# Modulated attention layer followed by an mLSTM layer over 256 tokens

A Trainium2 kernel in raw Bass, and a series of changes to it. Each change is traced through the code, then its result is given.

The kernel keeps the 256 x 2048 activations in `stream` and runs an attention layer in four head groups, then an mLSTM layer in eight heads, each with a modulated norm in front and a gated output. Sync streams weight granules into five `raw` slots; ScalarE makes `w_hi`, Vector makes `w_lo`, and TensorE forms each weight product from three matmuls of high and low parts. The semaphores `raw_in`, `hi_ready`, `lo_ready` and `granule_used` count granules through that ring. Modulation tiles pass through four `ada_raw` slots into the two halves of `ada_acc`, are summed by TensorE into a `mix` bank and evacuated. Each engine runs its own program of steps and tasks, and only counted semaphore waits order the engines against each other.

## The inputs

The reference program's inputs, by name, type and shape:

~~~text
x: float32 [1, 256, 2048]
c: float32 [1, 2048]
norm_w: float32 [2, 2048]
ada_w: float32 [2, 2048, 6144]
ada_b: float32 [2, 6144]
att_w_in: float32 [1, 2048, 8192]
att_q_norm: float32 [1, 128]
att_k_norm: float32 [1, 128]
att_w_out: float32 [1, 2048, 2048]
mlstm_w_in: float32 [1, 2048, 16400]
mlstm_gate_b: float32 [1, 16]
mlstm_conv_w: float32 [1, 4, 4096]
mlstm_norm_w: float32 [1, 4096]
mlstm_w_out: float32 [1, 4096, 2048]
~~~

## The kernel

This version passes the check below. Parts that the changes do not touch are left out, as marked.

~~~python
from contextlib import ExitStack
import concourse.bass as bass
from concourse import mybir
ALU = mybir.AluOpType
ACT = mybir.ActivationFunctionType
AX = mybir.AxisListType
F32 = mybir.dt.float32
F32R = mybir.dt.float32r
BF16 = mybir.dt.bfloat16
P = 128
D = 2048
SEQ = 256
NT = SEQ // P
KT = D // P
EPS = 1e-6
H0, HD = 16, 128
G0 = 4
HG = H0 // G0
H1, DK, DV = 8, 256, 512
QK1 = H1 * DK
VW1 = H1 * DV
TAPS = 4
SCALE0 = float(HD) ** -0.5
SCALE1 = float(DK) ** -0.5
MASKED = -1e36
NC = 512
KG = 2
UNIT = KT // KG
BODY = 5 * UNIT
HEAD = 4 * UNIT
LEAD = 5
NG0 = HEAD + (G0 - 1) * BODY + UNIT
NG = NG0 + HEAD + (H1 - 1) * BODY + UNIT
ADA_SLOTS = 4
CHUNKS = D // NC
C_ID, C_TRI, C_MASK, C_COS, C_SIN = 0, P, 3 * P, 4 * P, 4 * P + NT * HD
C_ALL = 4 * P + 2 * NT * HD
def build(nc, x, c, norm_w, ada_w, ada_b, att_w_in, att_q_norm, att_k_norm, att_w_out,
# ... lines 39 to 48 left out
    with ctx:
        def sb(name, shape, dt=F32):
            return ctx.enter_context(nc.sbuf_tensor(name, shape, dt))
# ... lines 52 to 84 left out
        work = sb("work", [P, 9728 + 4 * (SEQ + 3)])
        def part(a, n, pat=None, **kw):
            v = work[:, a:a + n]
            return v.rearrange(pat, **kw) if pat else v
# ... lines 89 to 151 left out
        BC_BANK = (0, 1, 3)
        proj = [[ctx.enter_context(nc.psum_tensor(f"proj{a}{t}", [P, NC], F32)) for t in range(NT)]
                for a in range(2)]
        mix = [ctx.enter_context(nc.psum_tensor(f"mix{i}", [P, NC], F32)) for i in range(4)]
        def sem(name):
            return ctx.enter_context(nc.semaphore(name))
# ... lines 158 to 197 left out
        raw_in = [ctx.enter_context(nc.semaphore(f"raw_in{i}")) for i in range(LEAD)]
        ada_in = [ctx.enter_context(nc.semaphore(f"ada_in{i}")) for i in range(ADA_SLOTS)]
        def wait(eng, sem, value):
            if not isinstance(value, int) or value > 0:
                eng.wait_ge(sem, value)
        def number(it, c):
            return it * BODY + c
        def fills(it, c):
            return it * (BODY // LEAD) + (c // LEAD + 1)
        MOD, GATE = 0, 1
        ADA_LOOP = 4 * KT
        ADA_GATE0 = ADA_LOOP + (G0 - 2) * 2 * KT
        ADA_GATE1 = ADA_GATE0 + 2 * KT
        def ada_at(count, span):
            at = {}
            for a in range(count):
                at.setdefault(a * span // count, []).append(a)
            return at
        AT_LOOP, AT_GATE0, AT_GATE1 = ada_at(2 * KT, 35), ada_at(2 * KT, 32), ada_at(2 * KT, 27)
        MIXED = 3 * UNIT
        def head0(i):
            if i >= MIXED:
                return 3, i - MIXED
            block, j = i // 6, i % 6
            return (j // 2, 2 * block + j % 2) if block == 3 else (j % 3, 2 * block + j // 3)
        H_STEPS = (2, 3)
        LO_STEPS = (5, 6, 8, 9, 10, 12)
        def mixed_at(b, a):
            steps = LO_STEPS if b else range(KT - 6, KT)
            return [i for j, i in enumerate(range(6 * b - 1, 6 * b + 5)) if steps[j] == a and 0 <= i < MIXED]
        SUM_LOOP = [(18, 3), (36, 3)]
        SUM_GATE0 = [(18, 3), (19, 2), (36, 3), (37, 2)]
        SUM_GATE1 = [(16, 3), (17, 3), (28, 0), (29, 1)]
        def load_raw(sp, it, c, src, tiles=KG):
            wait(sp, lo_ready, number(it, c) - LEAD + 1)
            sp.dma_start(raw[:, c % LEAD, :].rearrange("p (t n) -> p t n", t=tiles), src
                         ).then_inc(raw_in[c % LEAD], 16)
        def load_in0(sp, g, it, c, i):
            u, t0 = i // UNIT, KG * (i % UNIT)
            load_raw(sp, it, c, w_in0[:, t0:t0 + KG, bass.ds(u * D + g * NC, NC)])
        def load_in1(sp, h, it, c, i):
            u, t0 = i // UNIT, KG * (i % UNIT)
            if u == 0:
                half, t0 = i // 4, 2 * KG * (i % 4)
                load_raw(sp, it, c, w_in1[:, t0:t0 + 2 * KG, bass.ds(h * DK + half * QK1, DK)], 2 * KG)
            else:
                load_raw(sp, it, c, w_in1[:, t0:t0 + KG, bass.ds(2 * QK1 + (u - 1) * VW1 + h * DV, NC)])
        def load_out(sp, w, g, it, c, q):
            t0 = KG * (q % 2)
            load_raw(sp, it, c, w[:, bass.ds(g * 4 + t0, KG), (q // 2) * NC:(q // 2 + 1) * NC])
        def load_ada(sp, layer, kind, b, it, first, a):
            n = first + a
            cols = [slice(0, 2), bass.ds(b * NC, NC)] if kind == MOD else [slice(2, 3), bass.ds(b * 2 * NC, 2 * NC)]
            if a % KT == 0:
                wait(sp, ada_tile, it * (2 * KT) + (n - KT + 1))
                bias = ada_bias[0:1] if kind == MOD else ada_bias[0:1].rearrange("p s n -> p (s n)")
                sp.dma_start(bias, ada_rows[layer:layer + 1, cols[0], cols[1]]).then_inc(ada_bias_in, 16)
            wait(sp, ada_tile, it * (2 * KT) + (n - ADA_SLOTS + 1))
            dst = ada_raw[:, n % ADA_SLOTS]
            if kind == GATE:
                dst = dst.rearrange("p s n -> p (s n)")
            sp.dma_start(dst, ada[layer][:, a % KT, cols[0], cols[1]]).then_inc(ada_in[n % ADA_SLOTS], 16)
        def sp_group0(sp, it, ada_granule, at):
            for i in range(BODY):
                if i < HEAD:
                    load_in0(sp, it + 1, it, HEAD + i, i)
                else:
                    load_out(sp, w_out0, it, it, HEAD + i, i - HEAD)
                for a in at.get(i - LEAD, []):
                    ada_granule(a)
        def sp_group1(sp, it):
            for i in range(BODY):
                if i < HEAD:
                    load_in1(sp, it + 1, it, NG0 + HEAD + i, i)
                else:
                    load_out(sp, w_out1, it, it, NG0 + HEAD + i, i - HEAD)
        def sp_program(sp):
            sp.dma_start(const[:], consts[:, 0:C_COS]).then_inc(consts_in, 16)
            sp.dma_start(rows_c, c[0].rearrange("(t p) -> t p", p=P)).then_inc(rows_in, 16)
            sp.dma_start(rows_n, norm_w.rearrange("l (t p) -> (l t) p", p=P)).then_inc(rows_in, 16)
            sp.dma_start(rows_v, mlstm_norm_w[0].rearrange("(t p) -> t p", p=P)).then_inc(rows_in, 16)
            sp.dma_start(conv_rows, mlstm_conv_w[0]).then_inc(rows_in, 16)
            sp.wait_ge(bias_zeroed, 1)
            def mixed_granule(i):
                u, r = head0(i)
                load_in0(sp, 0, 0, i, u * UNIT + r)
            for b in range(4):
                for a in range(KT):
                    load_ada(sp, 0, MOD, b, 0, b * KT, a)
                    if b == 0 and a == 4:
                        sp.dma_start(stream[:], x_v).then_inc(x_in, 16)
                    for i in mixed_at(b, a + 1):
                        mixed_granule(i)
                if b == 0:
                    sp.dma_start(trig, consts[:, C_COS:C_ALL].rearrange("p (s t d) -> p s t d", s=2, t=NT)
                                 ).then_inc(norms_in, 16)
                    for i, w in enumerate((att_q_norm, att_k_norm)):
                        sp.dma_start(qk_norm[:, i, :], w[0:1, :].to_broadcast([P, HD])).then_inc(norms_in, 16)
            mixed_granule(MIXED - 1)
            for i in range(MIXED, HEAD):
                load_in0(sp, 0, 0, i, i)
            sp.dma_start(gate_b[:], mlstm_gate_b[0:1, :].to_broadcast([P, 2 * H1])).then_inc(gates_in, 16)
            sp.dma_start(gate_w[:], w_in1[:, :, 2 * QK1 + 3 * VW1:]).then_inc(gates_in, 16)
            with sp.Fori(0, G0 - 2) as it:
                sp_group0(sp, it, lambda a: load_ada(sp, 1, MOD, it * 2 + a // KT, it, ADA_LOOP, a), AT_LOOP)
            sp_group0(sp, G0 - 2, lambda a: load_ada(sp, 0, GATE, a // KT, 0, ADA_GATE0, a), AT_GATE0)
            base = HEAD + (G0 - 1) * BODY
            for q in range(UNIT):
                load_out(sp, w_out0, G0 - 1, 0, base + q, q)
            sp.wait_ge(ada_tile, ADA_GATE1)
            for q in range(CHUNKS):
                sp.dma_start(ada_raw[:, q], x_v[:, :, q * NC:(q + 1) * NC]).then_inc(x_again, 16)
            for i in range(HEAD):
                load_in1(sp, 0, 0, NG0 + i, i)
                for a in AT_GATE1.get(i - LEAD, []):
                    if a == 0:
                        sp.wait_ge(x1_chunk, CHUNKS)
# ... lines 315 to 318 left out
            base = NG0 + HEAD + (H1 - 1) * BODY
            for q in range(UNIT):
                load_out(sp, w_out1, H1 - 1, 0, base + q, q)
            for q in range(CHUNKS):
# ... lines 323 to 326 left out
        def hi(act, it, c):
            act.wait_ge(raw_in[c % LEAD], fills(it, c) * 16)
            wait(act, granule_used, number(it, c) - LEAD + 1)
            act.activation(w_hi[:, c % LEAD, :], raw[:, c % LEAD, :], ACT.Copy).then_inc(hi_ready, 1)
        def norm_act(act, layer):
            for q in range(CHUNKS):
                if layer == 0:
                    act.wait_ge(x_in, 16)
                else:
                    act.wait_ge(x1_chunk, q + 1)
                for t in range(NT):
                    act.activation(xn[:, t, q * NC:(q + 1) * NC], stream[:, t, q * NC:(q + 1) * NC],
                                   ACT.Square, accum_out=xsq[:, t, q:q + 1]).then_inc(xsq_ready, 1)
            act.wait_ge(xrs_step, 2 * (layer + 1))
            for q in range(CHUNKS):
                act.activation(xn[:, 0, q * NC:(q + 1) * NC], stream[:, 0, q * NC:(q + 1) * NC],
                               ACT.Copy, scale=xrs[:, 0:1]).then_inc(xn_act, 1)
        def turn_bank(layer, q):
            return mix[q % 4] if layer else mix[3 - q % 2]
        def h_make(act, layer, q):
            act.wait_ge(mod_out, q // 2 + 1 if layer == 0 else 2 * CHUNKS)
            act.wait_ge(ht_done, UNIT * layer + q + 1)
            wait(act, h_ready, UNIT * layer + q - 1)
            for k in range(2):
                kt = 2 * q + k
                ps = turn_bank(layer, q)[:, k * SEQ:(k + 1) * SEQ]
                act.activation(h_hi[:, kt, :], ps, ACT.Identity, scale=scale_c[:, layer, kt:kt + 1],
                               bias=shift_c[:, layer, kt:kt + 1])
                act.activation(h_full[:, q % 2, k * SEQ:(k + 1) * SEQ], ps, ACT.Identity,
                               scale=scale_c[:, layer, kt:kt + 1],
                               bias=shift_c[:, layer, kt:kt + 1]).then_inc(h_act, 1)
        def q_evac(act, g, end):
            wait(act, s0_done, g)
            qk_evac(act, g, 0, end)
        def qk_evac(act, g, u, end):
# ... lines 362 to 370 left out
            op.then_inc(in_evac, 1)
        def copy_evac(act, u, end, dst, func=ACT.Copy, banks=None):
            act.wait_ge(granule_used, end)
            for t in range(NT):
                op = act.activation(dst[:, t, :], (banks or proj[u % 2])[t][:], func)
            op.then_inc(in_evac, 1)
        def qkT_evac(act, g):
            act.wait_ge(qkt_done, g + 1)
            for h in range(HG):
                op = act.activation(qkT[:, h].rearrange("p s t -> p (s t)"), mix[h][:], ACT.Copy)
            op.then_inc(qkT_ready, 1)
        def exp0(act, g):
            act.wait_ge(max_step, 2 * g + 2)
            for h in range(HG):
                for t in range(NT):
                    a, b = (0, P) if t == 0 else (P, 3 * P)
                    i = t * HG + h
                    op = act.activation(p0[:, h, a:b], mix[h][:, a:b], ACT.Exp, scale=q_scale[:, i:i + 1],
                                        bias=neg_max[:, i:i + 1], accum_out=row_sum[:, i:i + 1])
            op.then_inc(p0_ready, 1)
        def pT0_evac(act, g):
            act.wait_ge(pt0_done, g + 1)
            for h in range(HG):
                op = act.activation(pT0[:, h, :], mix[h][:, 0:3 * P], ACT.Copy)
            op.then_inc(pT0_ready, 1)
        def y_hi_act(act, n, scales=None, y_hi=y_hi):
            act.wait_ge(yt_done, n + 1)
            for f in range(4):
                op = act.activation(y_hi[:, f, :], mix[2 + f // 2][:, (f % 2) * SEQ:(f % 2 + 1) * SEQ], ACT.Copy,
                                    **({} if scales is None else {"scale": vnorm_c[:, bass.ds(scales * 4 + f, 1)]}))
            op.then_inc(y_hi_ready, 1)
        def gate_evac(act, bank, b):
            act.wait_ge(gate_summed, b + 1)
            act.activation(gate[:, (b % CHUNKS) * NC:(b % CHUNKS + 1) * NC], mix[bank][:], ACT.Copy
                           ).then_inc(gate_out, 1)
        def act_group0(act, g, it, base):
            def end(u):
                return number(it, base + UNIT * (u + 1))
            tasks = {7: [lambda: q_evac(act, g, end(0))],
                     15: [lambda: qk_evac(act, g, 1, end(1))],
# ... lines 411 to 415 left out
        def conv_in(act, h, end):
            act.wait_ge(granule_used, end)
            for b in range(2):
                op = act.activation(qk_pad[:, 2 * b:2 * b + 2, TAPS - 1:],
                                    proj[0][b][:].rearrange("p (j t) -> p j t", j=2), ACT.Copy)
            op.then_inc(in_evac, 1)
        def silu_qk(act, h):
            act.wait_ge(conv_step, 16 * h + 16)
            act.activation(cv.rearrange("p j t -> p (j t)"), cv.rearrange("p j t -> p (j t)"), ACT.Silu
                           ).then_inc(qk1_ready, 1)
# ... lines 426 to 434 left out
        def pT1_evac(act, h):
            act.wait_ge(pt1_done, h + 1)
            act.activation(pT1, mix[1][:, 0:3 * P], ACT.Copy).then_inc(pT1_ready, 1)
        def squares1(act, h):
            act.wait_ge(pv1_done, h + 1)
            for t in range(NT):
                op = act.activation(y1[:, t, :], mix[2 + t][:], ACT.Square, accum_out=ss1[:, t:t + 1])
            op.then_inc(sq1_ready, 1)
        def bc_evac(act, heads):
            for h in heads:
                act.wait_ge(bc_done, h + 1)
                act.activation(a_bc[:, h, :], mix[BC_BANK[h % 3]][:, 0:3 * P], ACT.Copy).then_inc(bc_ready, 1)
        def act_group1(act, h, it, base):
            def end(u):
                return number(it, base + UNIT * (u + 1))
            return {7: [lambda: conv_in(act, h, end(0))],
                    12: [lambda: silu_qk(act, h)],
                    14: [lambda: decay1(act, h)],
# ... lines 453 to 457 left out
        def run(eng, prepare, it, base, n, tasks, start=0):
            for i in range(start, n):
                prepare(eng, it, base + i + LEAD)
                for task in tasks.get(i, []):
                    task()
        def merged(*tables):
            out = {}
            for t in tables:
                for i, tasks in t.items():
                    out.setdefault(i, []).extend(tasks)
            return out
        def gate_tasks(fn, places, b0):
            return {p: [lambda j=j, bank=bank: fn(bank, b0 + j)] for j, (p, bank) in enumerate(places)}
        def act_program(act):
            act.wait_ge(consts_in, 16)
# ... lines 473 to 477 left out
            for b in range(4):
                for i in range(5):
                    hi(act, 0, 6 * b + i)
                h_make(act, 0, 2 * b)
                h_make(act, 0, 2 * b + 1)
                hi(act, 0, 6 * b + 5)
            ends = {19: lambda: q_evac(act, 0, 20), 21: lambda: qk_evac(act, 0, 1, 22),
                    23: lambda: copy_evac(act, 2, 24, v0, banks=mix)}
            for i in range(19, MIXED):
                hi(act, 0, i + LEAD)
                if i in ends:
                    ends[i]()
            z_copy = lambda end: copy_evac(act, 3, end, z0.rearrange("p t h d -> p t (h d)"), ACT.Silu)
            run(act, hi, 0, 0, HEAD, {
                25: [lambda: qkT_evac(act, 0)], 27: [lambda: exp0(act, 0)], 30: [lambda: pT0_evac(act, 0)],
                31: [lambda: z_copy(HEAD)]}, MIXED)
            act.wait_ge(gates_in, 32)
            act.activation(gate_hi[:], gate_w[:], ACT.Copy).then_inc(gate_hi_ready, 1)
            with act.Fori(0, G0 - 2) as it:
                run(act, hi, it, HEAD, BODY, merged(
                    {1: [lambda: y_hi_act(act, it)]}, act_group0(act, it + 1, it, HEAD)))
            it = G0 - 2
            run(act, hi, it, HEAD, BODY, merged(
                {1: [lambda: y_hi_act(act, it)], 34: [lambda: y_hi_act(act, G0 - 1, None, y_hi_last)]},
                act_group0(act, G0 - 1, it, HEAD),
                gate_tasks(lambda bank, b: gate_evac(act, bank, b), SUM_GATE0, 0)))
            run(act, hi, 0, HEAD + (G0 - 1) * BODY, UNIT, {})
            norm_act(act, 1)
            for q in range(UNIT):
                h_make(act, 1, q)
            run(act, hi, 0, NG0, HEAD, merged(
                {8: [lambda: gates_exp(act)], 9: [lambda: gates_ln(act)],
                 11: [lambda: floor_exp(act), lambda: bc_evac(act, (0, 1, 2))],
                 12: [lambda: bc_evac(act, (3, 4, 5))], 13: [lambda: bc_evac(act, (6, 7))]},
                act_group1(act, 0, 0, NG0),
                gate_tasks(lambda bank, b: gate_evac(act, bank, b), SUM_GATE1, CHUNKS)))
            with act.Fori(0, H1 - 2) as it:
                run(act, hi, it, NG0 + HEAD, BODY, merged(
                    {1: [lambda: y_hi_act(act, it + G0, it)]}, act_group1(act, it + 1, it, NG0 + HEAD)))
            it = H1 - 2
            run(act, hi, it, NG0 + HEAD, BODY, merged(
                {1: [lambda: y_hi_act(act, it + G0, it)],
                 34: [lambda: y_hi_act(act, G0 + H1 - 1, H1 - 1, y_hi_last)]},
                act_group1(act, H1 - 1, it, NG0 + HEAD)))
            run(act, hi, 0, NG0 + HEAD + (H1 - 1) * BODY, UNIT - LEAD, {})
        def lo(dve, it, c):
            dve.wait_ge(hi_ready, number(it, c) + 1)
            dve.tensor_tensor(w_lo[:, c % LEAD, :], raw[:, c % LEAD, :], w_hi[:, c % LEAD, :].bitcast(F32),
                              ALU.subtract).then_inc(lo_ready, 1)
        def take_ada(dve, it, first, a):
            n = first + a
            dve.wait_ge(ada_in[n % ADA_SLOTS], it * (2 * KT // ADA_SLOTS * 16) + (n // ADA_SLOTS + 1) * 16)
            t, flat = a % KT, "p s n -> p (s n)"
            w, sum_ = ada_raw[:, n % ADA_SLOTS].rearrange(flat), ada_acc[:, a // KT % 2].rearrange(flat)
            if t:
                dve.wait_ge(ada_tile, it * (2 * KT) + n)
                other = sum_
            else:
                if first >= ADA_GATE1:
                    dve.wait_ge(gate_summed, 2 * (a // KT + 1))
                else:
                    wait(dve, ada_summed, it * 2 + (n // KT - 1))
                dve.wait_ge(ada_bias_in, it * 32 + (n // KT + 1) * 16)
                other = ada_bias[:].rearrange(flat)
            dve.scalar_tensor_tensor(out=sum_, in0=w, scalar=cond[:, t:t + 1], in1=other,
                                     op0=ALU.mult, op1=ALU.add).then_inc(ada_tile, 1)
        def ada_tasks(dve, it, first, at):
            return {i: [lambda a=a: take_ada(dve, it, first, a) for a in g] for i, g in at.items()}
        def mod_evac(dve, bank, k, layer, b):
            dve.wait_ge(ada_summed, k + 1)
            at = bass.ds(b * 4 + layer * KT, 4)
            dve.tensor_copy(shift_flat[:, at], mix[bank][:, 0:4])
            dve.scalar_tensor_tensor(out=scale_flat[:, at], in0=mix[bank][:, 4:8], scalar=1.0, in1=norm_c[:, at],
                                     op0=ALU.add, op1=ALU.mult).then_inc(mod_out, 1)
        def norm_sum(dve, layer):
            dve.wait_ge(xsq_ready, NT * CHUNKS * (layer + 1))
            dve.tensor_reduce(xss, xsq, AX.X, ALU.add).then_inc(xss_ready, 1)
        def norm_scale(dve, layer):
            dve.wait_ge(xrs_step, 2 * (layer + 1))
            for q in range(CHUNKS):
                dve.tensor_scalar(xn[:, 1, q * NC:(q + 1) * NC], stream[:, 1, q * NC:(q + 1) * NC],
                                  xrs[:, 1:2], None, ALU.mult).then_inc(xn_dve, 1)
        def h_rest(dve, layer, q):
            dve.wait_ge(h_act, KT * layer + 2 * (q + 1))
            dve.tensor_tensor(h_lo[:, 2 * q:2 * q + 2, :].rearrange("p k t -> p (k t)"), h_full[:, q % 2, :],
                              h_hi[:, 2 * q:2 * q + 2, :].rearrange("p k t -> p (k t)").bitcast(F32),
                              ALU.subtract).then_inc(h_ready, 1)
        def rope_tables(dve):
            dve.wait_ge(norms_in, 48)
            half = HD // 2
            for i in range(2):
                for t in range(NT):
                    dve.tensor_tensor(rope_a[:, i, t, :], trig[:, 0, t, :], qk_norm[:, i, :], ALU.mult)
                    dve.tensor_tensor(rope_b[:, i, t, 0:half], trig[:, 1, t, 0:half], qk_norm[:, i, half:HD], ALU.mult)
                    op = dve.tensor_tensor(rope_b[:, i, t, half:HD], trig[:, 1, t, half:HD], qk_norm[:, i, 0:half],
                                           ALU.mult)
            op.then_inc(rope_table, 1)
        def rope(dve, g, u):
            half = HD // 2
            dve.wait_ge(in_evac, 4 * g + u + 1)
            wait(dve, rope_done, 2 * g + u)
            if u == 0:
                wait(dve, pv0_done, g)
            src, dst = qk_in[:, u], rot[:, u]
            for t in range(NT):
                dve.tensor_tensor(dst[:, t], src[:, t], rope_a[:, u, t:t + 1, :].to_broadcast([P, HG, HD]), ALU.mult)
                dve.tensor_tensor(swapped[:, t, :, 0:half], src[:, t, :, half:HD],
                                  rope_b[:, u, t:t + 1, 0:half].to_broadcast([P, HG, half]), ALU.mult)
                op = dve.tensor_tensor(swapped[:, t, :, half:HD], src[:, t, :, 0:half],
                                       rope_b[:, u, t:t + 1, half:HD].to_broadcast([P, HG, half]), ALU.mult)
            op.then_inc(rope_part, 1)
            dve.wait_ge(rope_part, 3 * g + 1 + u)
            flat = "p t h d -> p (t h d)"
            op = dve.tensor_tensor(dst.rearrange(flat), dst.rearrange(flat), swapped.rearrange(flat), ALU.add)
            if u == 1:
                op.then_inc(rope_part, 1)
                dve.wait_ge(rope_part, 3 * g + 3)
                dve.wait_ge(qk_rs_step, 3 * g + 3)
                rs = qk_rs[:, 8:16].rearrange("p (n o) -> p n o", o=1).to_broadcast([P, 8, HD])
                op = dve.tensor_tensor(dst.rearrange("p t h d -> p (t h) d"), dst.rearrange("p t h d -> p (t h) d"),
                                       rs, ALU.mult)
            op.then_inc(rope_done, 1)
        def max0(dve, g):
            dve.wait_ge(s0_done, g + 1)
            for h in range(HG):
                for t in range(NT):
                    a, b = (0, P) if t == 0 else (P, 3 * P)
                    dve.reduce_max(row_max[:, t * HG + h:t * HG + h + 1], mix[h][:, a:b], AX.X)
            dve.tensor_scalar(q_scale, qk_rs[:, 0:8], SCALE0, None, ALU.mult).then_inc(max_step, 1)
            dve.wait_ge(max_step, 2 * g + 1)
            dve.scalar_tensor_tensor(out=neg_max, in0=row_max, scalar=-1.0, in1=q_scale,
                                     op0=ALU.mult, op1=ALU.mult).then_inc(max_step, 1)
        def inv0(dve, g):
            dve.wait_ge(p0_ready, g + 1)
            dve.reciprocal(inv_sum, row_sum).then_inc(inv0_ready, 1)
        def y0_out(dve, g):
# ... lines 614 to 622 left out
            op.then_inc(y_done, 1)
        def y_lo_dve(dve, n, scales=None, y_hi=y_hi, y_lo=y_lo):
            dve.wait_ge(y_hi_ready, n + 1)
            for f in range(4):
                src = mix[2 + f // 2][:, (f % 2) * SEQ:(f % 2 + 1) * SEQ]
                if scales is None:
                    op = dve.tensor_tensor(y_lo[:, f, :], src, y_hi[:, f, :].bitcast(F32), ALU.subtract)
                else:
                    op = dve.scalar_tensor_tensor(out=y_lo[:, f, :], in0=src, scalar=vnorm_c[:, bass.ds(scales * 4 + f, 1)],
                                                  in1=y_hi[:, f, :].bitcast(F32), op0=ALU.mult, op1=ALU.subtract)
            op.then_inc(y_lo_ready, 1)
        def out_evac0(dve, o, q, end):
            dve.wait_ge(granule_used, end)
            dve.wait_ge(out_evac, o * CHUNKS + (q + 2))
            for t in range(NT):
                x_t = stream[:, t, q * NC:(q + 1) * NC]
                op = dve.tensor_tensor(x_t, proj[q % 2][t][:], x_t, ALU.add)
            op.then_inc(out_evac, 1)
# ... lines 641 to 694 left out
        def y1_part(dve, h):
            dve.wait_ge(coef_step, 6 * h + 6)
            dve.wait_ge(in_evac, 4 * h + 19)
            for t in range(NT):
                op = dve.scalar_tensor_tensor(out=y1[:, t, :], in0=mix[2 + t][:], scalar=coef1[:, t:t + 1],
                                              in1=o1[:, t, :], op0=ALU.mult, op1=ALU.mult)
            op.then_inc(y_part, 1)
        def y1_out(dve, h):
            dve.wait_ge(y_part, h + 1)
            dve.wait_ge(in_evac, 4 * h + 20)
            for t in range(NT):
                op = dve.tensor_tensor(y1[:, t, :], y1[:, t, :], z1[:, t, :], ALU.mult)
            op.then_inc(y_done, 1)
        def gates_exp(act):
            act.wait_ge(g_step, 3)
            act.activation(g_b, g_a, ACT.Exp).then_inc(g_act, 1)
        def gates_ln(act):
            act.wait_ge(g_step, 4)
            act.activation(g_a, g_b, ACT.Ln).then_inc(g_act, 1)
        def floor_exp(act):
            act.wait_ge(m_done, 1)
            act.activation(neg_m_flat, mix[2][:, 0:16], ACT.Copy, scale=-1.0).then_inc(neg_m_ready, 1)
            act.activation(floor_m[:].rearrange("p t h -> p (t h)"), mix[2][:, 16:32], ACT.Exp, scale=-1.0
                           ).then_inc(floor_ready, 1)
        def gates_a(dve):
# ... lines 720 to 723 left out
            dve.wait_ge(g_step, 1)
            dve.tensor_scalar(g_a, g_pre[:, :, H1:], -1.0, None, ALU.mult).then_inc(g_step, 1)
            dve.wait_ge(g_step, 2)
            dve.tensor_tensor(g_a, g_a, g_pre[:, :, H1:], ALU.min).then_inc(g_step, 1)
        def gates_b(dve):
            dve.wait_ge(g_act, 1)
            dve.tensor_scalar(g_b, g_b, 1.0, None, ALU.add).then_inc(g_step, 1)
        def gates_c(dve):
            dve.wait_ge(g_act, 2)
            dve.tensor_scalar(log_f, g_pre[:, :, H1:], 0.0, None, ALU.min).then_inc(g_step, 1)
            dve.wait_ge(g_step, 5)
            dve.tensor_tensor(log_f, log_f, g_a, ALU.subtract).then_inc(g_step, 1)
# ... lines 736 to 745 left out
        def dve_group0(dve, g, y_at):
            return {8: [lambda: rope(dve, g, 0)], 16: [lambda: rope(dve, g, 1)], 22: [lambda: max0(dve, g)],
                    25: [lambda: inv0(dve, g)], y_at: [lambda: y0_out(dve, g)]}
        def dve_group1(dve, h, y_at):
            return merged({8 + tap: [lambda tap=tap: conv(dve, h, tap)] for tap in range(TAPS)},
                          {14: [lambda: p1_out(dve, h)], 24: [lambda: y1_part(dve, h)], y_at: [lambda: y1_out(dve, h)]})
        def dve_program(dve):
            dve.wait_ge(rows_turned, 1)
            dve.tensor_copy(norm_c[:], proj[0][0][:, 32:64])
            dve.tensor_copy(vnorm_c[:], proj[0][0][:, 64:96])
            dve.tensor_copy(conv_flat, proj[0][1][:, 0:P]).then_inc(rows_out, 1)
            dve.wait_ge(rows_out, 1)
            dve.wait_ge(cond_ready, 1)
            for b in range(5):
                for a in range(KT):
                    if b < 4:
                        take_ada(dve, 0, 0, b * KT + a)
                    if b == 0 and a == 8:
                        norm_sum(dve, 0)
                    if b == 0 and a == 10:
                        norm_scale(dve, 0)
                    if b == 1 and a == 14:
                        rope_tables(dve)
                    if b > 0 and a == 0:
                        mod_evac(dve, 2, b - 1, 0, b - 1)
                    if b > 0 and a in H_STEPS:
                        h_rest(dve, 0, 2 * (b - 1) + H_STEPS.index(a))
                    for i in mixed_at(b, a):
                        lo(dve, 0, i)
            dve.wait_ge(rope_table, 1)
            turned = {20: lambda: rope(dve, 0, 0), 22: lambda: rope(dve, 0, 1)}
            for i in range(19, MIXED):
                lo(dve, 0, i + LEAD)
                if i in turned:
                    turned[i]()
            run(dve, lo, 0, 0, HEAD, {27: [lambda: max0(dve, 0)], 28: [lambda: inv0(dve, 0)],
                                      31: [lambda: y0_out(dve, 0)]}, MIXED)
            dve.wait_ge(gate_hi_ready, 1)
            dve.tensor_tensor(gate_lo[:], gate_w[:], gate_hi[:].bitcast(F32), ALU.subtract).then_inc(gate_lo_ready, 1)
            dve.wait_ge(stream_zeroed, 1)
            def evacs0(it):
                return {HEAD + 2 * q + 1: [lambda q=q: out_evac0(dve, it, q, number(it, HEAD + HEAD + 2 * q + 2))]
                        for q in range(CHUNKS)}
            with dve.Fori(0, G0 - 2) as it:
                run(dve, lo, it, HEAD, BODY, merged(
                    {1: [lambda: y_lo_dve(dve, it)]}, dve_group0(dve, it + 1, 32), evacs0(it),
                    ada_tasks(dve, it, ADA_LOOP, AT_LOOP),
                    {p: [lambda j=j, bank=bank: mod_evac(dve, bank, it * 2 + (4 + j), 1, it * 2 + j)]
                     for j, (p, bank) in enumerate(SUM_LOOP)}))
            it = G0 - 2
            run(dve, lo, it, HEAD, BODY, merged(
                {1: [lambda: y_lo_dve(dve, it)], 34: [lambda: y_lo_dve(dve, G0 - 1, None, y_hi_last, y_lo_last)]},
                dve_group0(dve, it + 1, 32), evacs0(it), ada_tasks(dve, 0, ADA_GATE0, AT_GATE0)))
            dve.wait_ge(gate_out, CHUNKS)
            dve.wait_ge(x_again, 16 * CHUNKS)
            run(dve, lo, 0, HEAD + (G0 - 1) * BODY, UNIT, {
                2 * q + 1: [lambda q=q: out_evac0(dve, G0 - 1, q, HEAD + (G0 - 1) * BODY + 2 * q + 2), lambda q=q: layer0_end(dve, q)]
                for q in range(CHUNKS)})
            norm_sum(dve, 1)
            norm_scale(dve, 1)
            for q in range(UNIT):
                h_rest(dve, 1, q)
            dve.wait_ge(pad_zeroed, 1)
            run(dve, lo, 0, NG0, HEAD, merged(
                {7: [lambda: gates_a(dve)], 8: [lambda: gates_b(dve)], 9: [lambda: gates_c(dve)],
                 10: [lambda: gates_rows(dve)]},
                dve_group1(dve, 0, 31), ada_tasks(dve, 0, ADA_GATE1, AT_GATE1)))
            dve.wait_ge(gate_out, 2 * CHUNKS)
            def evacs1(it):
                return {HEAD + 2 * q + 1: [lambda q=q: out_evac1(dve, it + G0, q, number(it, NG0 + HEAD + HEAD + 2 * q + 2))]
                        for q in range(CHUNKS)}
            with dve.Fori(0, H1 - 2) as it:
                run(dve, lo, it, NG0 + HEAD, BODY, merged(
                    {1: [lambda: y_lo_dve(dve, it + G0, it)]}, dve_group1(dve, it + 1, 32), evacs1(it)))
            it = H1 - 2
            run(dve, lo, it, NG0 + HEAD, BODY, merged(
                {1: [lambda: y_lo_dve(dve, it + G0, it)],
                 34: [lambda: y_lo_dve(dve, G0 + H1 - 1, H1 - 1, y_hi_last, y_lo_last)]},
                dve_group1(dve, it + 1, 32), evacs1(it)))
            base = NG0 + HEAD + (H1 - 1) * BODY
            for i in range(UNIT):
                if i < UNIT - LEAD:
                    lo(dve, 0, base + i + LEAD)
                if i % 2:
                    out_evac1(dve, G0 + H1 - 1, i // 2, base + i + 1)
        def gpsimd_program(pool):
# ... lines 832 to 839 left out
            def norm_power(layer):
                pool.wait_ge(xss_ready, layer + 1)
                pool.tensor_scalar(xrs, xss, 1.0 / D, EPS, ALU.mult, ALU.add).then_inc(xrs_step, 1)
                pool.wait_ge(xrs_step, 2 * layer + 1)
                pool.tensor_tensor(xrs, xrs, neg_half[:, 0:2], ALU.pow).then_inc(xrs_step, 1)
# ... lines 845 to 859 left out
            with pool.Fori(0, H1) as h:
                pool.wait_ge(sq1_ready, h + 1)
                pool.wait_ge(den_step, 3 * h + 3)
                pool.tensor_tensor(t1, inv1, inv1, ALU.mult).then_inc(coef_step, 1)
                for n, (operand, op) in enumerate(((ss1, ALU.mult), (per_dv[:], ALU.mult),
                                                   (eps_c[:, 0:NT], ALU.add), (neg_half[:, 0:NT], ALU.pow))):
                    pool.wait_ge(coef_step, 6 * h + (n + 1))
# ... lines 867 to 869 left out
        def slot(w, c, k):
            return w[:, c % LEAD, k * NC:(k + 1) * NC]
        def three(pe, out_, a_hi, a_lo, b_hi, b_lo, start, stop, **kw):
            pe.matmul(out_, a_hi, b_hi, start=start, stop=False, **kw)
            pe.matmul(out_, a_hi, b_lo, start=False, stop=False, **kw)
            return pe.matmul(out_, a_lo, b_hi, start=False, stop=stop, **kw)
        def unit_wait(pe, n, u, o):
            wait(pe, in_evac, n - 1)
            if u < 2:
                pe.wait_ge(out_evac, o * CHUNKS + (1 + u))
        def granule_in(pe, it, c, u, r, banks=None):
            pe.wait_ge(lo_ready, number(it, c) + 1)
            for k in range(KG):
# ... lines 883 to 886 left out
                               kt == 0, kt == KT - 1)
            op.then_inc(granule_used, 1)
        def granule_qk1(pe, it, c, r):
            pe.wait_ge(lo_ready, number(it, c) + 1)
            for k in range(2 * KG):
                kt = 2 * KG * (r % 4) + k
                for j in range(2):
                    w = slice(k * DK + j * P, k * DK + (j + 1) * P)
                    op = three(pe, proj[0][r // 4][:, j * SEQ:(j + 1) * SEQ], w_hi[:, c % LEAD, w],
                               w_lo[:, c % LEAD, w], h_hi[:, kt, :], h_lo[:, kt, :],
                               kt == 0 and j == 0, kt == KT - 1, skip_group_check=True)
            op.then_inc(granule_used, 1)
        def granule_out(pe, o, it, c, q, n=None, y_hi=y_hi, y_lo=y_lo):
            j = q // 2
            pe.wait_ge(lo_ready, number(it, c) + 1)
            if q == 0:
                pe.wait_ge(y_lo_ready, o + 1)
            if q % 2 == 0:
                if j < 2 and n is not None:
                    pe.wait_ge(in_evac, n - 1 + j)
                else:
                    pe.wait_ge(out_evac, o * CHUNKS + (j + 1))
            for k in range(KG):
                f = KG * (q % 2) + k
                for t in range(NT):
                    a, b = y_hi[:, f, t * P:(t + 1) * P], y_lo[:, f, t * P:(t + 1) * P]
                    op = three(pe, proj[j % 2][t][:], a, b, slot(w_hi, c, k), slot(w_lo, c, k), f == 0, f == 3)
            op.then_inc(granule_used, 1)
# ... lines 915 to 924 left out
        def turn_x(pe, layer, q):
            pe.wait_ge(xn_act, CHUNKS * layer + q // 2 + 1)
            pe.wait_ge(xn_dve, CHUNKS * layer + q // 2 + 1)
            before = q - (4 if layer else 2)
            if before >= 0:
                pe.wait_ge(h_act, KT * layer + 2 * (before + 1))
# ... lines 931 to 936 left out
        def mod_sum(pe, bank, k, which):
            pe.wait_ge(ada_tile, k * KT + KT)
            for j in range(8):
                op = pe.matmul(mix[bank][:, j:j + 1], ada_acc[:, which, j // 4, j % 4 * P:(j % 4 + 1) * P],
                               ones[:, 0:1], start=True, stop=True)
            op.then_inc(ada_summed, 1)
        def gate_sum(pe, bank, b):
            first = (ADA_GATE0 if b < CHUNKS else ADA_GATE1) // KT
            pe.wait_ge(ada_tile, (first + b % CHUNKS // 2 + 1) * KT)
            op = pe.matmul(mix[bank][:], ones[:], ada_acc[:, b // 2 % 2, b % 2, :], start=True, stop=True)
            op.then_inc(gate_summed, 1)
# ... lines 948 to 956 left out
        def masked(pe, bank):
            return pe.matmul(bank, ident_b[:], mask_b[:], start=False, stop=True)
        def scores0(pe, g):
            pe.wait_ge(qkT_ready, g + 1)
# ... lines 961 to 968 left out
        def turn_p0(pe, g):
            pe.wait_ge(p0_ready, g + 1)
            for h in range(HG):
                for i in range(3):
                    op = pe.transpose(mix[h][:, i * P:(i + 1) * P], p0[:, h, i * P:(i + 1) * P], ident)
            op.then_inc(pt0_done, 1)
        def pv0(pe, g):
# ... lines 976 to 982 left out
            op.then_inc(pv0_done, 1)
        def turn_y(pe, n, y, mods=None):
            if mods is not None:
                pe.wait_ge(mod_out, mods)
# ... lines 987 to 992 left out
        def pe_group0(pe, g, free, count):
            return {20: [lambda: turn_qk0(pe, g, free, count)], 22: [lambda: scores0(pe, g)],
                    27: [lambda: turn_p0(pe, g)], 31: [lambda: pv0(pe, g)]}
        def sum_behind(pe, bank_sem, count, sum_, *args):
            pe.wait_ge(bank_sem, count)
            sum_(pe, *args)
        def gates1(pe):
            pe.wait_ge(gate_lo_ready, 1)
            for t in range(NT):
                for kt in range(KT):
                    op = three(pe, mix[t][:, 0:2 * H1], h_hi[:, kt, t * P:(t + 1) * P], h_lo[:, kt, t * P:(t + 1) * P],
                               gate_hi[:, kt, :], gate_lo[:, kt, :], kt == 0, kt == KT - 1)
            op.then_inc(gates_done, 1)
# ... lines 1006 to 1041 left out
        def turn_p1(pe, h):
            pe.wait_ge(p1_ready, h + 1)
            for i in range(3):
                op = pe.transpose(mix[1][:, i * P:(i + 1) * P], p1[:, i * P:(i + 1) * P], ident)
            op.then_inc(pt1_done, 1)
# ... lines 1047 to 1055 left out
        def pe_group1(pe, h):
            return {14: [lambda: scores1(pe, h)], 17: [lambda: turn_p1(pe, h)], 19: [lambda: pv1(pe, h)]}
        def pe_segment(pe, it, base, layer, group, o, tasks, out_too, before=None):
            for i in range(BODY if out_too else HEAD):
                u, r = i // UNIT, i % UNIT
# ... lines 1061 to 1072 left out
        def pe_program(pe):
# ... lines 1074 to 1110 left out
            def rest_of_h(i):
                for q in {1: [4, 5], 2: [6, 7]}.get(i, []):
                    turn_x(pe, 1, q)
                pe.wait_ge(h_ready, UNIT + min(UNIT, 2 * (i + 1)))
            for q in range(4):
                turn_x(pe, 1, q)
# ... lines 1117 to 1137 left out
        def _(sp):
            sp_program(sp)
        @block.scalar
        def _(act):
            act_program(act)
        @block.vector
        def _(dve):
            dve_program(dve)
        @block.gpsimd
        def _(pool):
            gpsimd_program(pool)
        @block.tensor
        def _(pe):
            pe_program(pe)
_INS = ["x", "c", "norm_w", "ada_w", "ada_b", "att_w_in", "att_q_norm", "att_k_norm", "att_w_out",
# ... lines 1153 to 1169 left out
def kernel(**inputs):
# ... lines 1171 to 1176 left out
    args = [nc.dram_tensor(n, a.shape, mybir.dt.from_np(a.dtype), kind="ExternalInput").ap()
            for n, a in arrays.items()]
    out = nc.dram_tensor("out_0", (1, SEQ, D), F32, kind="ExternalOutput").ap()
# ... lines 1180 to 1183 left out
~~~

## The check

Each version is built for the chip and then run in the instruction-level simulator with its race detector on. The run must end, and the outputs must be finite and agree with the reference within bounds. A version can fail by a data race (a PSUM bank conflict among them), a semaphore race, a deadlock, NaN or inf, wrong values, a read of memory that it has not written, or a refusal by the build. The simulator fills memory that was never written with NaN and refuses most reads of bytes that still belong to an earlier tile.

## Change 1, to the kernel above

~~~diff
--- before.py
+++ after.py
@@ -220,11 +220,6 @@
                 return 3, i - MIXED
             block, j = i // 6, i % 6
             return (j // 2, 2 * block + j % 2) if block == 3 else (j % 3, 2 * block + j // 3)
-        H_STEPS = (2, 3)
-        LO_STEPS = (5, 6, 8, 9, 10, 12)
-        def mixed_at(b, a):
-            steps = LO_STEPS if b else range(KT - 6, KT)
-            return [i for j, i in enumerate(range(6 * b - 1, 6 * b + 5)) if steps[j] == a and 0 <= i < MIXED]
         SUM_LOOP = [(18, 3), (36, 3)]
         SUM_GATE0 = [(18, 3), (19, 2), (36, 3), (37, 2)]
         SUM_GATE1 = [(16, 3), (17, 3), (28, 0), (29, 1)]
@@ -286,14 +281,17 @@
                     load_ada(sp, 0, MOD, b, 0, b * KT, a)
                     if b == 0 and a == 4:
                         sp.dma_start(stream[:], x_v).then_inc(x_in, 16)
-                    for i in mixed_at(b, a + 1):
-                        mixed_granule(i)
+                    if a >= KT - 6 and a < KT - 1:
+                        i = 6 * b + a - (KT - 6)
+                        u, r = head0(i)
+                        load_in0(sp, 0, 0, i, u * UNIT + r)
+                u, r = head0(6 * b + 5)
+                load_in0(sp, 0, 0, 6 * b + 5, u * UNIT + r)
                 if b == 0:
                     sp.dma_start(trig, consts[:, C_COS:C_ALL].rearrange("p (s t d) -> p s t d", s=2, t=NT)
                                  ).then_inc(norms_in, 16)
                     for i, w in enumerate((att_q_norm, att_k_norm)):
                         sp.dma_start(qk_norm[:, i, :], w[0:1, :].to_broadcast([P, HD])).then_inc(norms_in, 16)
-            mixed_granule(MIXED - 1)
             for i in range(MIXED, HEAD):
                 load_in0(sp, 0, 0, i, i)
             sp.dma_start(gate_b[:], mlstm_gate_b[0:1, :].to_broadcast([P, 2 * H1])).then_inc(gates_in, 16)
@@ -756,22 +754,21 @@
             dve.tensor_copy(conv_flat, proj[0][1][:, 0:P]).then_inc(rows_out, 1)
             dve.wait_ge(rows_out, 1)
             dve.wait_ge(cond_ready, 1)
-            for b in range(5):
+            for b in range(4):
                 for a in range(KT):
-                    if b < 4:
-                        take_ada(dve, 0, 0, b * KT + a)
+                    take_ada(dve, 0, 0, b * KT + a)
                     if b == 0 and a == 8:
                         norm_sum(dve, 0)
                     if b == 0 and a == 10:
                         norm_scale(dve, 0)
-                    if b == 1 and a == 14:
+                    if b == 1 and a == 4:
                         rope_tables(dve)
-                    if b > 0 and a == 0:
-                        mod_evac(dve, 2, b - 1, 0, b - 1)
-                    if b > 0 and a in H_STEPS:
-                        h_rest(dve, 0, 2 * (b - 1) + H_STEPS.index(a))
-                    for i in mixed_at(b, a):
-                        lo(dve, 0, i)
+                    if a >= KT - 5:
+                        lo(dve, 0, 6 * b + a - (KT - 5))
+                mod_evac(dve, 2, b, 0, b)
+                h_rest(dve, 0, 2 * b)
+                h_rest(dve, 0, 2 * b + 1)
+                lo(dve, 0, 6 * b + 5)
             dve.wait_ge(rope_table, 1)
             turned = {20: lambda: rope(dve, 0, 0), 22: lambda: rope(dve, 0, 1)}
             for i in range(19, MIXED):
~~~

The change issues the first 24 weight granules' loads and `lo` steps, with `mod_evac` and `h_rest`, inside each modulation block instead of spreading them into the next one by `mixed_at`, and moves `rope_tables` earlier. Two things are to be checked: whether the waits among `lo`, `hi`, `h_rest`, `mod_sum` and `granule_used` form no cycle, and whether granules 0 to 23 are each loaded once, in order.

In the kernel, `lo` of granule 6b+4 (b from 1 to 3) stands at step 12 of block b, before `take_ada` 16b+13. It waits for `hi`, which waits for `granule_used` 6b, while `mod_sum` of sum b waits for `ada_tile` 16b+16. TensorE's unchanged program therefore has granules up to 6b-1 before sum b, and likewise the transposes behind the two `h_rest` calls at steps 2 and 3.

The new Vector order asks for no more. `lo` 6b to 6b+4 need `granule_used` up to 6b, whose granules end with block b-1's. `mod_evac` needs sum b, whose sixteen tiles are taken. `lo(dve, 0, 6 * b + 5)` needs granule 6b, which uses tiles 4b and 4b+1 from `h_rest(dve, 0, 2 * b)` before it. ScalarE runs five `hi`, two `h_make`, one `hi`: the same order, so no circle closes.

Sync loads 6b to 6b+4 at steps 10 to 14 and 6b+5 after step 15: 0 to 23, once each, ascending. Granule 6b+5 waits for `lo_ready` 6b+1, given at Vector's step 11. The `norms_in` loads follow granule 5's load, so `rope_tables` at step 4 of block 1 waits for nothing that stands behind it.

Verdict: it passes the check.

Result: the version passed the check.

## Change 2, to the kernel above

This one passes the check and is taken as given; a later change starts from it.

~~~diff
--- before.py
+++ after.py
@@ -225,7 +225,7 @@
         def mixed_at(b, a):
             steps = LO_STEPS if b else range(KT - 6, KT)
             return [i for j, i in enumerate(range(6 * b - 1, 6 * b + 5)) if steps[j] == a and 0 <= i < MIXED]
-        SUM_LOOP = [(18, 3), (36, 3)]
+        SUM_LOOP = [(18, 3), (38, 3)]
         SUM_GATE0 = [(18, 3), (19, 2), (36, 3), (37, 2)]
         SUM_GATE1 = [(16, 3), (17, 3), (28, 0), (29, 1)]
         def load_raw(sp, it, c, src, tiles=KG):
~~~

## Change 3, on top of change 2

~~~diff
--- before.py
+++ after.py
@@ -213,7 +213,11 @@
             for a in range(count):
                 at.setdefault(a * span // count, []).append(a)
             return at
-        AT_LOOP, AT_GATE0, AT_GATE1 = ada_at(2 * KT, 35), ada_at(2 * KT, 32), ada_at(2 * KT, 27)
+        def two_blocks(first, second):
+            return {p + a: [n * KT + a] for n, p in enumerate((first, second)) for a in range(KT)}
+        AT_LOOP = two_blocks(0, 19)
+        AT_GATE0 = two_blocks(0, 19)
+        AT_GATE1 = ada_at(2 * KT, 27)
         MIXED = 3 * UNIT
         def head0(i):
             if i >= MIXED:
~~~

The change replaces the even spread of `AT_LOOP` and `AT_GATE0` by two runs of sixteen consecutive steps, starting at steps 0 and 19. Two things are to be checked: whether `sp_group0`, which looks up `i - LEAD`, issues every modulation load that `take_ada` waits for, and whether each half of `ada_acc` is complete when summed and is summed before `take_ada` restarts it.

`two_blocks(0, 19)` gives tiles 0 to 15 to steps 0 to 15 and tiles 16 to 31 to steps 19 to 34. `sp_group0` runs i to 39, so `i - LEAD` reaches exactly 34 and all 32 loads are issued. The load for step p follows raw granule p+5, whose `load_raw` waits for `lo` of granule p, made at Vector's step p-5. The slot wait is for the tile four earlier, taken by step p-4. Both come before Vector's wait at step p.

Half 0 of `ada_acc` is complete at step 15 and half 1 at step 34. The loop sums them at 18 and 38, `gate_sum` at 18 and 19, then 36 and 37, each behind an `ada_tile` multiple of 16 that covers its half. In the loop tile 0 (n = 64) waits for `ada_summed` 2it+3, which includes sum 2it+2, the last of half 0; tile 16 waits for 2it+4. The gate tiles at n = 128 and 144 wait for 7 and 8, and the loop leaves 8. `AT_GATE1` restarts behind `gate_summed` 2 and 4.

Verdict: it passes the check.

Result: the version passed the check.

## Change 4, on top of change 3

~~~diff
--- before.py
+++ after.py
@@ -559,6 +559,9 @@
         def norm_scale(dve, layer):
             dve.wait_ge(xrs_step, 2 * (layer + 1))
             for q in range(CHUNKS):
+                if layer == 1 and q > 1:
+                    h_rest(dve, 1, 2 * (q - 2))
+                    h_rest(dve, 1, 2 * (q - 2) + 1)
                 dve.tensor_scalar(xn[:, 1, q * NC:(q + 1) * NC], stream[:, 1, q * NC:(q + 1) * NC],
                                   xrs[:, 1:2], None, ALU.mult).then_inc(xn_dve, 1)
         def h_rest(dve, layer, q):
@@ -807,7 +810,7 @@
                 for q in range(CHUNKS)})
             norm_sum(dve, 1)
             norm_scale(dve, 1)
-            for q in range(UNIT):
+            for q in range(4, UNIT):
                 h_rest(dve, 1, q)
             dve.wait_ge(pad_zeroed, 1)
             run(dve, lo, 0, NG0, HEAD, merged(
~~~

The change moves the first four second-layer `h_rest` calls into `norm_scale`, ahead of its last two chunks, and starts the later loop at 4. Two things are to be checked: whether `h_make` and `turn_x` can supply the `h_act` counts those calls await before `xn_dve` passes 2 and 3 chunks of that layer, and whether each `h_rest(dve, 1, q)` runs once and in order.

ScalarE's `norm_act` writes all four of its second-layer chunks without waiting for `xn_dve`, then starts `h_make`. On TensorE, `turn_x(pe, 1, q)` for q = 0 and 1 needs `xn_act` and `xn_dve` at 5, and for q = 2 and 3 at 6; with `before` negative it awaits no `h_act`. Vector has finished two chunks, so `xn_dve` is 6, before the first moved call. `h_rest(dve, 1, 0)` to `h_rest(dve, 1, 3)` await `h_act` 18, 20, 22 and 24. `h_make` for chunks 0 to 3 awaits `h_ready` 7, 8, 9 and 10: layer 0 gives the first two, `h_rest` of chunks 0 and 1 the others. Each wait points at a smaller index or at an earlier step of the same chunk, and none at chunk 2 or 3 of `xn_dve`.

The condition `layer == 1 and q > 1` yields chunks 0 and 1 at q = 2, chunks 2 and 3 at q = 3. The later loop runs 4 to 7. Each call runs once in ascending order, so `h_ready` climbs from 8 to 16 with finished chunks and the `h_full` halves alternate as `h_make` expects.

Verdict: it passes the check.

Result: the version passed the check.

## Change 5, on top of change 3

~~~diff
--- before.py
+++ after.py
@@ -229,7 +229,7 @@
         def mixed_at(b, a):
             steps = LO_STEPS if b else range(KT - 6, KT)
             return [i for j, i in enumerate(range(6 * b - 1, 6 * b + 5)) if steps[j] == a and 0 <= i < MIXED]
-        SUM_LOOP = [(18, 3), (38, 3)]
+        SUM_LOOP = [(18, 3), (36, 3)]
         SUM_GATE0 = [(18, 3), (19, 2), (36, 3), (37, 2)]
         SUM_GATE1 = [(16, 3), (17, 3), (28, 0), (29, 1)]
         def load_raw(sp, it, c, src, tiles=KG):
@@ -343,6 +343,9 @@
                                    ACT.Square, accum_out=xsq[:, t, q:q + 1]).then_inc(xsq_ready, 1)
             act.wait_ge(xrs_step, 2 * (layer + 1))
             for q in range(CHUNKS):
+                if layer == 1 and q > 1:
+                    h_make(act, 1, 2 * (q - 2))
+                    h_make(act, 1, 2 * (q - 2) + 1)
                 act.activation(xn[:, 0, q * NC:(q + 1) * NC], stream[:, 0, q * NC:(q + 1) * NC],
                                ACT.Copy, scale=xrs[:, 0:1]).then_inc(xn_act, 1)
         def turn_bank(layer, q):
@@ -507,7 +510,7 @@
                 gate_tasks(lambda bank, b: gate_evac(act, bank, b), SUM_GATE0, 0)))
             run(act, hi, 0, HEAD + (G0 - 1) * BODY, UNIT, {})
             norm_act(act, 1)
-            for q in range(UNIT):
+            for q in range(4, UNIT):
                 h_make(act, 1, q)
             run(act, hi, 0, NG0, HEAD, merged(
                 {8: [lambda: gates_exp(act)], 9: [lambda: gates_ln(act)],
@@ -559,6 +562,9 @@
         def norm_scale(dve, layer):
             dve.wait_ge(xrs_step, 2 * (layer + 1))
             for q in range(CHUNKS):
+                if layer == 1 and q > 1:
+                    h_rest(dve, 1, 2 * (q - 2))
+                    h_rest(dve, 1, 2 * (q - 2) + 1)
                 dve.tensor_scalar(xn[:, 1, q * NC:(q + 1) * NC], stream[:, 1, q * NC:(q + 1) * NC],
                                   xrs[:, 1:2], None, ALU.mult).then_inc(xn_dve, 1)
         def h_rest(dve, layer, q):
~~~

The change returns the second `SUM_LOOP` step to 36, and places second-layer `h_make` and `h_rest` calls between the chunks of `norm_act` and `norm_scale`, with ScalarE's later loop starting at 4. Two things are to be checked: whether each second-layer `h_rest` runs once, so that `h_ready` counts finished chunks, and whether each half of `h_full` holds the intended chunk when `h_rest` reads it.

Every `h_rest` adds one to `h_ready`. `norm_scale` now runs it for chunks 0 to 3, which takes the count from 8 to 12, but Vector's later loop still reads `for q in range(UNIT)` and runs those four again. On TensorE `rest_of_h(0)` waits for `h_ready` 10, which the first two calls supply, and `granule_qk1` then reads `h_lo[:, kt, :]` from kt = 0. The second `h_rest(dve, 1, 0)` writes `h_lo[:, 0:2, :]`. Its only wait is `h_act` 18, met since `h_make(act, 1, 0)`; that count puts it behind the transposes, not behind the granule's matmuls. TensorE's read and Vector's rewrite of `h_lo` have no order.

`h_full` has two halves, chosen by `q % 2`. The first `h_rest(dve, 1, 2)` waited for `h_act` 22, so half 0 no longer holds chunk 0 when the repeated call subtracts chunk 0's `h_hi` from it. That second fault gives a wrong value; the unordered write of `h_lo` is met at the call itself. Step 36 of `SUM_LOOP` is harmless: the last tile is at 34.

Verdict: it fails with a data race.

Result: the version failed with a data race.

~~~text
RaceCondition: Single-core race (core 0)
WRITE(h_lo) without proper synchronization with prior op READ(h_lo) which is PE instruction #2332, but this WRITE is only synchronized with PE instructions through #2327.
Prior Instruction I-7419 :  PE Matmult out=[dt.float32@proj00_set+256:[[512, 128], [1, 256]]] in=[dt.float32r@h_lo_set:[[4096, 128], [1, 256]], dt.float32r@w_hi_set+128:[[5120, 128], [1, 128]]] start_tensor_calc=False stop_tensor_calc=False tile_size=(128, 128) tile_position=(0, 0) 
Current Instruction I-4286 : DVE TensorTensor wait:S[h_act]>=18 out=[dt.float32r@h_lo_set:[[4096, 128], [1, 512]]] in=[dt.float32@work_set+4096:[[10764, 128], [1, 512]], dt.float32@h_hi_set:[[4096, 128], [1, 512]]] op=AluOpType.subtract  update:S[h_ready]++1
~~~

## Change 6, to the kernel above

~~~diff
--- before.py
+++ after.py
@@ -339,6 +339,9 @@
                                    ACT.Square, accum_out=xsq[:, t, q:q + 1]).then_inc(xsq_ready, 1)
             act.wait_ge(xrs_step, 2 * (layer + 1))
             for q in range(CHUNKS):
+                if layer == 1 and q > 1:
+                    h_make(act, 1, 2 * (q - 2))
+                    h_make(act, 1, 2 * (q - 2) + 1)
                 act.activation(xn[:, 0, q * NC:(q + 1) * NC], stream[:, 0, q * NC:(q + 1) * NC],
                                ACT.Copy, scale=xrs[:, 0:1]).then_inc(xn_act, 1)
         def turn_bank(layer, q):
@@ -503,7 +506,7 @@
                 gate_tasks(lambda bank, b: gate_evac(act, bank, b), SUM_GATE0, 0)))
             run(act, hi, 0, HEAD + (G0 - 1) * BODY, UNIT, {})
             norm_act(act, 1)
-            for q in range(UNIT):
+            for q in range(4, UNIT):
                 h_make(act, 1, q)
             run(act, hi, 0, NG0, HEAD, merged(
                 {8: [lambda: gates_exp(act)], 9: [lambda: gates_ln(act)],
@@ -555,6 +558,9 @@
         def norm_scale(dve, layer):
             dve.wait_ge(xrs_step, 2 * (layer + 1))
             for q in range(CHUNKS):
+                if layer == 1 and q > 1:
+                    h_rest(dve, 1, 2 * (q - 2))
+                    h_rest(dve, 1, 2 * (q - 2) + 1)
                 dve.tensor_scalar(xn[:, 1, q * NC:(q + 1) * NC], stream[:, 1, q * NC:(q + 1) * NC],
                                   xrs[:, 1:2], None, ALU.mult).then_inc(xn_dve, 1)
         def h_rest(dve, layer, q):
@@ -803,7 +809,7 @@
                 for q in range(CHUNKS)})
             norm_sum(dve, 1)
             norm_scale(dve, 1)
-            for q in range(UNIT):
+            for q in range(4, UNIT):
                 h_rest(dve, 1, q)
             dve.wait_ge(pad_zeroed, 1)
             run(dve, lo, 0, NG0, HEAD, merged(
~~~

The change places the first four second-layer `h_make` and `h_rest` calls between the chunks of `norm_act` and `norm_scale`, and starts both later loops at 4. Two things are to be checked: whether the waits on `ht_done`, `h_act`, `h_ready`, `xn_act` and `xn_dve` form no cycle with `turn_x`, and whether each chunk passes once through `h_make` and `h_rest`, in order.

Before ScalarE and Vector reach their first inserted calls, both have written two second-layer chunks, so `xn_act` and `xn_dve` are 6. `turn_x(pe, 1, q)` for q = 0 to 3 needs 5, 5, 6 and 6 and no `h_act`, so `ht_done` reaches 12 without chunks 2 and 3. `h_make` of chunks 0 and 1 needs `h_ready` 7 and 8, left by layer 0. `h_rest` of 0 and 1 needs `h_act` 18 and 20 from them. `h_make` of 2 and 3 needs `h_ready` 9 and 10 from those, and `h_rest` of 2 and 3 needs 22 and 24. `turn_x(pe, 1, 4)` then wants both xn counts at 7 and `h_act` 18, all from earlier work. The chain only ascends.

At q = 2 both functions handle chunks 0 and 1, at q = 3 chunks 2 and 3, and both later loops are `range(4, UNIT)`. Each chunk passes once through `h_make` and once through `h_rest`, ascending, so `h_act` and `h_ready` count finished chunks and each `h_full` half is read before its reuse.

Verdict: it passes the check.

Result: the version passed the check.

## Change 7, on top of change 1

~~~diff
--- before.py
+++ after.py
@@ -213,13 +213,22 @@
             for a in range(count):
                 at.setdefault(a * span // count, []).append(a)
             return at
-        AT_LOOP, AT_GATE0, AT_GATE1 = ada_at(2 * KT, 35), ada_at(2 * KT, 32), ada_at(2 * KT, 27)
+        def two_blocks(first, second):
+            return {p + a: [n * KT + a] for n, p in enumerate((first, second)) for a in range(KT)}
+        AT_LOOP = two_blocks(0, 19)
+        AT_GATE0 = two_blocks(0, 19)
+        AT_GATE1 = ada_at(2 * KT, 27)
         MIXED = 3 * UNIT
         def head0(i):
             if i >= MIXED:
                 return 3, i - MIXED
             block, j = i // 6, i % 6
             return (j // 2, 2 * block + j % 2) if block == 3 else (j % 3, 2 * block + j // 3)
+        H_STEPS = (2, 3)
+        LO_STEPS = (5, 6, 8, 9, 10, 12)
+        def mixed_at(b, a):
+            steps = LO_STEPS if b else range(KT - 6, KT)
+            return [i for j, i in enumerate(range(6 * b - 1, 6 * b + 5)) if steps[j] == a and 0 <= i < MIXED]
         SUM_LOOP = [(18, 3), (36, 3)]
         SUM_GATE0 = [(18, 3), (19, 2), (36, 3), (37, 2)]
         SUM_GATE1 = [(16, 3), (17, 3), (28, 0), (29, 1)]
@@ -292,6 +301,7 @@
                                  ).then_inc(norms_in, 16)
                     for i, w in enumerate((att_q_norm, att_k_norm)):
                         sp.dma_start(qk_norm[:, i, :], w[0:1, :].to_broadcast([P, HD])).then_inc(norms_in, 16)
+            mixed_granule(MIXED - 1)
             for i in range(MIXED, HEAD):
                 load_in0(sp, 0, 0, i, i)
             sp.dma_start(gate_b[:], mlstm_gate_b[0:1, :].to_broadcast([P, 2 * H1])).then_inc(gates_in, 16)
@@ -337,6 +347,9 @@
                                    ACT.Square, accum_out=xsq[:, t, q:q + 1]).then_inc(xsq_ready, 1)
             act.wait_ge(xrs_step, 2 * (layer + 1))
             for q in range(CHUNKS):
+                if layer == 1 and q > 1:
+                    h_make(act, 1, 2 * (q - 2))
+                    h_make(act, 1, 2 * (q - 2) + 1)
                 act.activation(xn[:, 0, q * NC:(q + 1) * NC], stream[:, 0, q * NC:(q + 1) * NC],
                                ACT.Copy, scale=xrs[:, 0:1]).then_inc(xn_act, 1)
         def turn_bank(layer, q):
@@ -501,7 +514,7 @@
                 gate_tasks(lambda bank, b: gate_evac(act, bank, b), SUM_GATE0, 0)))
             run(act, hi, 0, HEAD + (G0 - 1) * BODY, UNIT, {})
             norm_act(act, 1)
-            for q in range(UNIT):
+            for q in range(4, UNIT):
                 h_make(act, 1, q)
             run(act, hi, 0, NG0, HEAD, merged(
                 {8: [lambda: gates_exp(act)], 9: [lambda: gates_ln(act)],
@@ -553,6 +566,9 @@
         def norm_scale(dve, layer):
             dve.wait_ge(xrs_step, 2 * (layer + 1))
             for q in range(CHUNKS):
+                if layer == 1 and q > 1:
+                    h_rest(dve, 1, 2 * (q - 2))
+                    h_rest(dve, 1, 2 * (q - 2) + 1)
                 dve.tensor_scalar(xn[:, 1, q * NC:(q + 1) * NC], stream[:, 1, q * NC:(q + 1) * NC],
                                   xrs[:, 1:2], None, ALU.mult).then_inc(xn_dve, 1)
         def h_rest(dve, layer, q):
~~~

The change adds `two_blocks` schedules, the unused `mixed_at` helpers and a `mixed_granule(MIXED - 1)` call, and places second-layer `h_make` and `h_rest` calls inside `norm_act` and `norm_scale`. Two things are to be checked: whether granule 23 is loaded once, so that `raw_in` agrees with `fills`, and whether each second-layer `h_rest` runs once, so that `h_ready` counts finished chunks.

In the version it starts from, Sync's block b = 3 ends with the load of granule 6 * b + 5 = 23. The added `mixed_granule(MIXED - 1)` loads granule 23 again directly after. Both calls reach `load_raw` with `c % LEAD` = 3: both wait only for `lo_ready` 19, write `raw[:, 3, :]` and add 16 to `raw_in[3]`. `fills(0, 23)` is 5, so the first load completes the expected 80 and the second carries it to 96. Nothing makes the second wait for 80, and the Trainium skill, "DMA: Bandwidth & Descriptors", states that two DMAs on one queue are not ordered in their writes. Two writes to the same `raw` slot are unordered. The wait for 96 in `hi` of granule 28 can also be met by the duplicate's count.

`norm_scale` runs `h_rest` for chunks 0 to 3, and Vector's later loop, still `range(UNIT)`, repeats them, so `h_ready` reaches 16 with chunks 4 to 7 unwritten. That second fault lies in the second layer; the duplicate load stands in the first layer's head and is met first.

Verdict: it fails with a data race.

Result: the version failed with a data race.

~~~text
RaceCondition: Single-core race (core 0)
WRITE(raw) without proper synchronization with prior op WRITE(raw) that updates raw_in3 to 80, but this WRITE only waited on raw_in3 >= 64. Both are SDMA packets (numbered per (queue, engine) ring, over the whole run, in the order their producers registered them): prior is packets on HWDGE queue of SP (qSPDynamicHW) engines 0,1,2,3,4,5,6,7,8,9,10,11,12,13,14,15 (#100 on engine 0); current is packets on HWDGE queue of SP (qSPDynamicHW) engines 0,1,2,3,4,5,6,7,8,9,10,11,12,13,14,15 (#101 on engine 0): same ring (engine 0), but no packet from #100 up to (not including) #101 carries DMB or WB, and [cut]
[cut]
~~~
